# A change to a kernel

A Trainium2 kernel in Tile. Each change is traced through the code before it is run; then its result is given, and at the end why.

## The inputs

From the reference program:

~~~python
D_MODEL = 1024
BATCH = 1
SEQ = 1024
DEPTH = 1
PLE_DIM = 256
D_RG = D_MODEL // 2
RG_BLOCKS = 8
RG_BLOCK = D_RG // RG_BLOCKS
CONV_WIDTH = 4
RG_C = 8.0
D_HG = D_MODEL // 2
HG_HEAD_DIM = 128
HG_HEADS = D_HG // HG_HEAD_DIM
HG_CHUNK = 64
D_MIX = D_RG + D_HG
D_IN = 2 * D_RG + 4 * D_HG
EPS = 1e-6
DEPTH_2 = 2
CHUNK = 64
Q_BLOCK = 128
N_A = DEPTH_2 // 2
N_B = DEPTH_2 - N_A
ALPHA = (2.0 * DEPTH_2) ** 0.25
BETA = (8.0 * DEPTH_2) ** -0.25
A_HEAD_DIM = 64
A_HEADS = D_MODEL // A_HEAD_DIM
LORA_W = 64
LORA_A = 64
LORA_G = 128
GN_EPS = 64e-5
B_HEAD_DIM = 64
B_HEADS = D_MODEL // (2 * B_HEAD_DIM)
SUBLN_EPS = 1e-5
REL_BUCKETS = 32
REL_MAX_DIST = 128
D_FF = 4 * D_MODEL
LN_EPS = 1e-5
_drawn_inputs = setup_inputs
def setup_inputs(seed=0):
    out = dict(first_inputs(seed))
    for name, value in second_inputs(seed + 1).items():
        if name != "x":
            out[name + "_2"] = value
    return out
def setup_inputs(seed=0):
    import zlib
    import numpy as np
    out = dict(_drawn_inputs(seed))
    spreads = {}
    factors = {'rg_ba': 8.0,
     'rg_bx': 7.06,
     'hg_lb': 8.0,
     'ple_norm_w': 3.186,
     'b_ple_gate': 3.121,
     'a_w1_2': 8.0,
     'a_w2_2': 8.0,
     'a_a0_2': 7.095,
     'a_k_k_2': 6.255,
     'a_k_a_2': 5.414,
     'a_lnx_g_2': 5.913,
     'a_lnx_b_2': 8.0,
     'b_subln_g_2': 5.21}
    for name, (base, spread) in spreads.items():
        noise = np.random.default_rng([zlib.crc32(name.encode()), seed]).standard_normal(out[name].shape)
        drawn = base * np.exp(spread * noise) if base else spread * noise
        out[name] = __import__('jax').numpy.asarray(drawn.astype(out[name].dtype))
    for name, factor in factors.items():
        out[name] = (out[name] * factor).astype(out[name].dtype)
    return out
~~~

## The kernel

This version passes the check below. Parts that the changes do not touch are left out, as marked.

~~~python
import math
from contextlib import ExitStack
import concourse.bass as bass
from concourse import mybir
F32 = mybir.dt.float32
F32R = mybir.dt.float32r
I32 = mybir.dt.int32
AF = mybir.ActivationFunctionType
ALU = mybir.AluOpType
AX = mybir.AxisListType
PSUM = bass.MemoryType.PSUM
DRAM = bass.MemoryType.DRAM
P = 128
T = 1024
D = 1024
# ... lines 16 to 26 left out
def cols(j):
    return slice(j * P, j * P + P)
def half(h):
    return slice(h * H2, h * H2 + H2)
class Net:
# ... lines 32 to 35 left out
    def pool(self, ctx, name, bufs, side="left", space=None):
        kw = {} if space is None else {"space": space}
        if space is not DRAM:
            kw["reuse_waits"] = "tile"
        if space is None:
            kw["side"] = side
        return ctx.enter_context(self.tc.tile_pool(name=name, bufs=bufs, **kw))
# ... lines 43 to 66 left out
    def unit(self, wp, src, r0, nk, colstarts, width):
# ... lines 68 to 73 left out
        for i, c in enumerate(colstarts):
            for k0 in range(0, nk, kk):
# ... lines 76 to 78 left out
                s = slice(i * width, (i + 1) * width)
# ... lines 80 to 83 left out
        n = len(ks)
        for i, k in enumerate(ks):
            ah, al = wl(k)
            bh, bl = xr(k)
            nc.tensor.matmul(out=ps, lhsT=ah, rhs=bh, start=first and i == 0, stop=False)
            nc.tensor.matmul(out=ps, lhsT=ah, rhs=bl, start=False, stop=False)
            nc.tensor.matmul(out=ps, lhsT=al, rhs=bh, start=False, stop=last and i == n - 1)
    def transp(self, out, in_):
        p = in_.shape[0]
        b = in_.base_partition() if callable(in_.base_partition) else in_.base_partition
        self.nc.tensor.transpose(out, in_, self.ident[b : b + p, b : b + p])
    def tok_to_feat(self, pp, src, put):
        for g in range(2):
            ps = pp.tile([P, 512], F32, tag="ax", name="psT", bufs=self.axb)
            for i in range(4):
                self.transp(ps[:, cols(i)], src[:, cols(4 * g + i)])
            put(g, ps.rearrange("p (a b) -> p a b", a=4))
    def setup(self):
        nc, t, cp = self.nc, self.t, self.cp
        c = cp.tile([P, t["c_cst"].shape[1]], F32, name="cst")
        nc.scalar.dma_start(out=c, in_=t["c_cst"])
        self.ident = c[:, 0:128]
        self.glam = c[:, 128:256]
        self.wkvm = c[:, 256:384]
        self.bones = c[:, 384:512]
        self.sel2 = c[:, 512:514]
        self.epsc = c[:, 514:515]
        self.scan = c[:, 516:1028]
        rows1 = [("conv_w", 16), ("conv_b", 4), ("rg_ba", 4), ("rg_bx", 4), ("rg_lambda", 4), ("hg_lb", 8), ("hg_norm_w", 1)]
        rows2 = [("a_mu_2", 48), ("a_w0_2", 8), ("a_a0_2", 8), ("a_k_k_2", 8), ("a_k_a_2", 8), ("a_r_k_2", 8)]
        self.vec = {}
        with ExitStack() as ctx:
            sp = self.pool(ctx, "vs", 1)
            pp = self.pool(ctx, "vp", 2, space=PSUM)
            for i, rows in enumerate((rows1, rows2)):
                r = sp.tile([P, P], F32, name=f"vr{i}")
                nr = sum(n for _, n in rows)
                o = 0
                for name, n in rows:
                    a = t[name]
                    fl = a.rearrange(" ".join("abcd"[: len(a.shape)]) + " -> (" + " ".join("abcd"[: len(a.shape)]) + ")")
                    nc.gpsimd.dma_start(out=r[o : o + n, :], in_=fl.rearrange("(r p) -> r p", p=P))
                    o += n
                ps = pp.tile([P, P], F32, name="vps")
                self.transp(ps[:, :nr], r[:nr, :])
                v = cp.tile([P, nr], F32, name=f"vec{i}")
                nc.scalar.copy(out=v, in_=ps[:, :nr])
                o = 0
                for name, n in rows:
                    self.vec[name] = v[:, o : o + n]
                    o += n
    def stage1(self, yh, yl):
        nc, t = self.nc, self.t
        with ExitStack() as ctx:
            up = self.pool(ctx, "u", 1)
            uh = up.tile([P, NK, T], F32R, name="uh")
            ul = up.tile([P, NK, T], F32R, name="ul")
            wp = self.pool(ctx, "w1", 2)
            self.wraw = 2
            pp = self.pool(ctx, "ps1", 4, space=PSUM)
            with ExitStack() as c2:
                xp = self.pool(c2, "x1", 2)
                nw = self.rowvec(xp, t["norm_mix_w"][0], "nmw")
                for h in range(2):
                    ssq = xp.tile([P, 4], F32, name="ssq")
                    xs = []
                    for i in range(4):
                        m = 4 * h + i
                        x = xp.tile([P, D], F32, tag="x", name="x", bufs=4)
                        nc.sync.dma_start(out=x, in_=t["x"][0, m * P : m * P + P, :])
                        jk = xp.tile([P, D], F32, tag="junk", name="junk", bufs=1)
                        self.act(jk, x, AF.Square, accum_out=ssq[:, i : i + 1])
                        xs.append(x)
                    ms = xp.tile([P, 4], F32, name="ms")
                    self.ts(ms, ssq, 1.0 / D, ALU.mult, EPS, ALU.add)
                    rs = self.rsqrt(xp, ms, 4)
                    for i in range(4):
                        m = 4 * h + i
                        self.stt(xs[i], xs[i], rs[:, i : i + 1], nw, ALU.mult, ALU.mult)
                        def put(g, ps, m=m):
# ... lines 164 to 170 stand in the diff
                ("h", 0), ("h", 1), ("r", 0), ("h", 2), ("h", 3), ("r", 1),
            ]
            def colsof(u):
                if u[0] == "h":
                    return [1536 + u[1] * P, 1024 + u[1] * P, 2048 + u[1] * P, 2560 + u[1] * P]
                j = 2 * u[1]
                return [j * P, 512 + j * P, (j + 1) * P, 512 + (j + 1) * P]
            subs = []
            for u in units:
                for q, c in enumerate(colsof(u)):
                    subs.append((u, q, c))
            loaded = {}
            def load(i):
                if i < len(subs):
                    loaded[i] = self.unit(wp, t["w_in"][0], 0, NK, [subs[i][2]], P)
            load(0)
            load(1)
            load(2)
            st = {}
            for i, (u, part, c) in enumerate(subs):
                wh, wl = loaded.pop(i)
                pss = []
                for h in range(2):
                    ps = pp.tile([P, 512], F32, tag="mm", name="psmm")
                    self.mm3(
                        ps,
                        lambda k: (wh[:, k], wl[:, k]),
                        lambda k: (uh[:, k, half(h)], ul[:, k, half(h)]),
                        range(NK),
                    )
                    pss.append(ps)
                load(i + 3)
                if u[0] == "r":
                    j = 2 * u[1] + part // 2
                    if part % 2 == 0:
                        st = self.rg_x(wk, pp, j, pss)
                    else:
                        self.rg_g(wk, j, pss, st, yh, yl)
                elif part == 0:
                    st = self.gla_f(wk, pss)
                elif part == 1:
                    self.gla_q(wk, u[1], pss, st)
                elif part == 2:
                    self.gla_v(wk, pp, pss, st)
                else:
                    self.gla(wk, sm, pp, u[1], pss, st, yh, yl)
    def rg_setup(self, sm, gp):
        nc, t = self.nc, self.t
        lam = self.vec["rg_lambda"]
        cp = self.cp
        z = sm.tile([P, 4], F32, name="rga")
        e = sm.tile([P, 4], F32, name="rgb")
        p = sm.tile([P, 4], F32, name="rgc")
        self.ts(z, lam, -1.0, ALU.mult)
        self.tt(z, lam, z, ALU.max)
        self.act(e, z, AF.Exp, scale=-1.0)
        self.ts(z, e, 2.0, ALU.add)
        nc.vector.reciprocal(out=z, in_=z)
        self.tt(z, z, e, ALU.mult)
        self.tt(e, z, z, ALU.mult)
        terms = [2.0 / (2 * i + 1) for i in range(10)]
        nc.vector.memset(p, terms[-1])
        for c in terms[-2::-1]:
            self.tt(p, p, e, ALU.mult)
            self.ts(p, p, c, ALU.add)
        self.tt(p, p, z, ALU.mult)
        self.ts(z, lam, -1.0, ALU.mult, 0.0, ALU.max)
        self.tt(p, p, z, ALU.add)
        self.sp8 = cp.tile([P, 4], F32, name="sp8")
        self.nsp8 = cp.tile([P, 4], F32, name="nsp8")
        self.ts(self.sp8, p, 8.0, ALU.mult)
        self.ts(self.nsp8, p, -8.0, ALU.mult)
        hl = self.vec["hg_lb"]
        m = sm.tile([P, 4], F32, name="rgm")
        e0 = sm.tile([P, 8], F32, name="rge")
        self.tt(m, hl[:, 0:4], hl[:, 4:8], ALU.max)
        self.tt(e0[:, 0:4], hl[:, 0:4], m, ALU.subtract)
        self.tt(e0[:, 4:8], hl[:, 4:8], m, ALU.subtract)
        self.act(e0, e0, AF.Exp)
        self.lb = cp.tile([P, 4], F32, name="lb")
        self.oml = cp.tile([P, 4], F32, name="oml")
        self.tt(m, e0[:, 0:4], e0[:, 4:8], ALU.add)
        nc.vector.reciprocal(out=m, in_=m)
        self.tt(self.lb, e0[:, 0:4], m, ALU.mult)
        self.ts(self.oml, self.lb, -1.0, ALU.mult, 1.0, ALU.add)
        self.gw = {}
        for name in ("rg_wa", "rg_wx"):
            w = gp.tile([P, 4, P], F32, name=name)
            nc.gpsimd.memset(w, 0.0)
            for b in range(2):
                r = slice(64 * b, 64 * b + 64)
                nc.gpsimd.dma_start(
                    out=w[r, :, r], in_=t[name][0].rearrange("(j b) i o -> b i j o", b=2)[b]
                )
            self.gw[name] = w
    def rg_x(self, wk, pp, j, pss):
        nc = self.nc
        cw, cb = self.vec["conv_w"], self.vec["conv_b"]
        prev_x = None
        st = []
        for h in range(2):
            cx = wk.tile([P, 516], F32, tag="cx", name="cx", bufs=2)
            if h == 0:
                nc.vector.memset(cx[:, 0:4], 0.0)
            else:
# ... lines 276 to 282 stand in the diff
            pr = pp.tile([P, 512], F32, tag="ax", name="pr")
# ... lines 284 to 292 stand in the diff
        return st
    def rg_g(self, wk, j, pss, st, yh, yl):
# ... lines 295 to 311 stand in the diff
            as_.append(a)
        prev_h = None
        for h in range(2):
            (r, g), th, sg = st[h], ths[h], sgs[h]
            self.act(th, th, AF.Sqrt)
            if h == 0:
                nc.vector.memset(th[:, 0:1], 1.0)
            self.tt(g, g, th, ALU.mult)
            nc.vector.tensor_tensor_scan(
                out=r, data0=as_[h], data1=g, initial=0.0 if h == 0 else prev_h[:, 511:512], op0=ALU.mult, op1=ALU.add
            )
            prev_h = r
            self.tt(sg, r, sg, ALU.mult)
            self.split(yh[:, j, half(h)], yl[:, j, half(h)], sg)
    def gla_f(self, wk, pss):
# ... lines 327 to 333 stand in the diff
    def gla_q(self, wk, hd, pss, st):
        nc = self.nc
# ... lines 336 to 342 stand in the diff
        for s in st["s"]:
# ... lines 344 to 350 stand in the diff
            self.tt(qe, qe, s, ALU.mult)
            self.stt(ke, ke, self.oml[:, hd : hd + 1], b, ALU.mult, ALU.mult)
# ... lines 353 to 364 stand in the diff
        nc = self.nc
# ... lines 366 to 378 stand in the diff
            )
# ... lines 380 to 403 stand in the diff
                else:
                    self.stt(Sn, S, eb[:, 64 * c + 63 : 64 * c + 64], d, ALU.mult, ALU.add)
                S = Sn
            po = pp.tile([P, 512], F32, tag="ax", name="po")
            for m in range(4):
                o = po[:, cols(m)]
                nc.tensor.matmul(out=o, lhsT=sc[:, cols(m)], rhs=vk[:, cols(m)], start=True, stop=False, skip_group_check=True)
                for b in range(2):
                    s0 = states[2 * m + b]
                    if s0 is None:
# ... lines 414 to 420 stand in the diff
            self.ts(ss, ss, 1.0 / P, ALU.mult, EPS, ALU.add)
            rs = self.rsqrt(sm, ss, 4)
            self.tt(
                sq.rearrange("p (m n) -> p m n", m=4), po.rearrange("p (m n) -> p m n", m=4),
                rs.unsqueeze(2).to_broadcast([P, 4, P]), ALU.mult,
            )
            py = pp.tile([P, 512], F32, tag="ax", name="py")
            for m in range(4):
                self.transp(py[:, cols(m)], sq[:, cols(m)])
            self.stt(gs, py, self.vec["hg_norm_w"], gs, ALU.mult, ALU.mult)
            self.split(yh[:, 4 + hd, half(h)], yl[:, 4 + hd, half(h)], gs)
    def stage2(self, yh, yl, xf, x1d):
        nc, t = self.nc, self.t
        with ExitStack() as ctx:
            wp = self.pool(ctx, "w2", 2)
            self.wraw = 2
            rp = self.pool(ctx, "r2", 1)
            wk = self.pool(ctx, "wk2", 2)
            pp = self.pool(ctx, "ps2", 4, space=PSUM)
            X = []
            for m in range(NT):
                x = rp.tile([P, D], F32, name=f"x{m}")
                nc.sync.dma_start(out=x, in_=t["x"][0, m * P : m * P + P, :])
                X.append(x)
            nw = rp.tile([P, D], F32, tag="nw", name="nw")
            nc.sync.dma_start(out=nw, in_=t["ple_norm_w"][0].partition_broadcast(P))
            pt = rp.tile([P, 2, T], F32, name="pt")
            for m in range(NT):
                pm = wk.tile([P, 256], F32, tag="pm", name="pm", bufs=1)
                nc.sync.dma_start(out=pm, in_=t["p"][0, 0, m * P : m * P + P, :])
                ps = pp.tile([P, 512], F32, tag="ax", name="psp")
                for i in range(2):
                    self.transp(ps[:, cols(i)], pm[:, cols(i)])
                nc.scalar.copy(out=pt[:, :, cols(m)], in_=ps[:, :256].rearrange("p (a b) -> p a b", a=2))
            def act(k):
                return yh[:, k, cols(m)], yl[:, k, cols(m)]
            for q in range(4):
                c = slice(256 * q, 256 * q + 256)
                wh, wl = self.unit(wp, t["w_out"][0], 0, NK, [256 * q], 256)
                for m in range(NT):
                    ps = pp.tile([P, 512], F32, tag="mm", name="psm")[:, :256]
                    self.mm3(ps, act, lambda k: (wh[:, k], wl[:, k]), range(NK))
                    self.tt(X[m][:, c], X[m][:, c], ps, ALU.add)
                    if q < 3:
                        continue
                    hn = self.rms(wk, X[m], nw)
                    def put(g, ps, m=m):
                        self.split(yh[:, 4 * g : 4 * g + 4, cols(m)], yl[:, 4 * g : 4 * g + 4, cols(m)], ps)
                    self.tok_to_feat(pp, hn, put)
            fw = rp.tile([P, D], F32, tag="nw", name="fw")
            nc.sync.dma_start(out=fw, in_=t["final_norm_w"].partition_broadcast(P))
            for q in range(4):
                c = slice(256 * q, 256 * q + 256)
                wh, wl = self.unit(wp, t["w_ple_gate"][0], 0, NK, [256 * q], 256)
                wpl = wk.tile([P, 2, 256], F32, tag="wpl", name="wpl")
                nc.sync.dma_start(out=wpl, in_=t["w_ple_proj"][0][:, c].rearrange("(k p) f -> p k f", p=P))
                bg = wk.tile([P, 256], F32, tag="bg", name="bg")
                nc.sync.dma_start(out=bg, in_=t["b_ple_gate"][0][c].partition_broadcast(P))
                for m in range(NT):
                    ps = pp.tile([P, 512], F32, tag="mm", name="psg")[:, :256]
                    self.mm3(ps, act, lambda k: (wh[:, k], wl[:, k]), range(NK))
                    pq = pp.tile([P, 512], F32, tag="ax", name="pq")[:, :256]
                    for k in range(2):
                        nc.tensor.matmul(out=pq, lhsT=pt[:, k, cols(m)], rhs=wpl[:, k], start=k == 0, stop=k == 1)
                    g = wk.tile([P, 256], F32, tag="g", name="g")
                    self.tt(g, ps, bg, ALU.add)
                    self.act(g, g, AF.Sigmoid)
                    self.tt(g, pq, g, ALU.mult)
                    self.tt(X[m][:, c], X[m][:, c], g, ALU.add)
                    if q < 3:
                        continue
                    x1 = self.rms(wk, X[m], fw)
                    nc.sync.dma_start(out=x1d[m * P : m * P + P, :], in_=x1)
                    self.to_xf(pp, x1, xf, m)
    def to_xf(self, pp, x1, xf, m):
        def put(g, ps):
            self.nc.scalar.copy(out=xf[:, 4 * g : 4 * g + 4, 1 + m * P : 1 + m * P + P], in_=ps)
        self.tok_to_feat(pp, x1, put)
    def rms(self, wk, x, w):
        r = wk.tile([P, D], F32, tag="rms", name="rmsx", bufs=1)
# ... lines 501 to 518 left out
    def stage3a(self, cx, xf, abd, vd, wkv):
        nc, t = self.nc, self.t
        with ExitStack() as ctx:
# ... lines 522 to 557 left out
                x = wk.tile([P, H2], F32, tag="wk", name="mx")
# ... lines 559 to 564 left out
            def lora_w(nm, lo, n):
                raw = wp.tile([P, NK, P], F32, tag="wr", name="lraw", bufs=2)
                src = t[nm][0].rearrange("(k p) f -> p k f", p=P)
# ... lines 568 to 577 left out
            def steps_mix(i, h, dst):
                return [lambda k=k: dst.append(mix1(i, k, h * H2, "m")) for k in range(NK)]
            def steps_v(h, xv):
                t0 = h * H2
                st = {}
                def step(nh, q):
                    if q == 0:
                        st["ps"] = [pp.tile([P, 512], F32, tag="ax", name="psv") for _ in range(4)]
                    ps = st["ps"]
                    wh, wl = self.unit(wp, t["a_w_v_2"][0], 2 * q * P, 2, [512 * nh], 512)
                    for m in range(4):
                        self.mm3(
                            ps[m],
                            lambda k: (xv[2 * q + k][0][:, cols(m)], xv[2 * q + k][1][:, cols(m)]),
# ... lines 592 to 594 left out
                            v = wk.tile([P, 512], F32, tag="wk", name="v")
# ... lines 596 to 602 left out
            def dense(nm, f, x):
                wh, wl = self.unit(wp, t[nm][0], 0, NK, [f * P], P)
# ... lines 605 to 607 left out
            def steps_k(xk, ks, n16):
                st = {}
                def step(f):
# ... lines 611 to 616 left out
                    sq = wk.tile([P, 512], F32, tag="wk", name="sq")
                    self.act(sq, p, AF.Square, scale=self.vec["a_k_k_2"][:, f : f + 1])
                    nc.tensor.matmul(out=pn, lhsT=h16[:, f], rhs=sq, start=f == 0, stop=f == NK - 1)
                    ks.append(kr)
                    if f == NK - 1:
                        s = wk.tile([P, 512], F32, tag="wk", name="s16")[:16]
                        self.ts(s, pn, 1e-24, ALU.max)
                        y = wk.tile([P, 512], F32, tag="wk", name="y16")[:16]
                        a = wk.tile([P, 512], F32, tag="wk", name="a16")[:16]
                        self.newton(y, a, s)
                        n16.append(y)
                return [lambda f=f: step(f) for f in range(NK)]
            def steps_wa(h, out):
                st = {}
                def step(i, k):
# ... lines 632 to 637 left out
                    if i == 1 and k == NK - 1:
                        x = wk.tile([P, H2], F32, tag="wk", name="sx")
                        self.act(x[0:64], ps[0:64], AF.Tanh)
                        nc.scalar.copy(out=x[64:128], in_=ps[64:128])
                        th = lp.tile([P, H2], F32R, tag="th", name="th")
                        tl = lp.tile([P, H2], F32R, tag="tl", name="tl")
                        self.split(th, tl, x)
                        out.extend((th, tl))
# ... lines 646 to 654 left out
                        g = wk.tile([P, H2], F32, tag="wk", name="g")
# ... lines 656 to 658 left out
            def steps_r(h, xr, ks, n16, la):
                tail = []
                def step(f):
# ... lines 662 to 666 left out
                    if f < NK:
                        tail.append(self.time_mix(wk, f, h, pr, ks[f], ps, cst, abd))
# ... lines 669 to 686 left out
            solve = w.solve(0, lambda name: pp.tile([P, 512], F32, tag="ax", name=name))
            sides = [[] for _ in range(NK + 2)]
            for i, z in enumerate(solve["scores"]):
                sides[i // 2].append(z)
            sides[2].append(solve["start"])
            for u, z in enumerate(solve["subs"]):
                sides[4 + u // 7].append(z)
            sides[9].append(solve["finish"])
# ... lines 695 to 705 left out
    def time_mix_pe(self, pp, f, n16, la, cst):
        nc = self.nc
        th, tl = la
        w2h, w2l = cst["w2"]
        ps = []
        for b in range(2):
            r = slice(64 * b, 64 * b + 64)
            p = pp.tile([P, 512], F32, tag="sm", name="psl2", bufs=1)
            nc.tensor.matmul(out=p, lhsT=w2h[r, cols(f)], rhs=th[r], start=True, stop=False)
            nc.tensor.matmul(out=p, lhsT=w2h[r, cols(f)], rhs=tl[r], start=False, stop=False)
            nc.tensor.matmul(out=p, lhsT=w2l[r, cols(f)], rhs=th[r], start=False, stop=True)
            ps.append(p)
# ... lines 718 to 720 left out
    def time_mix(self, wk, f, h, pr, kr, ps, cst, abd):
# ... lines 722 to 724 left out
        def tmp(name):
            return wk.tile([P, 512], F32, tag="wk", name=name)
        def v3(x):
            return x.rearrange("p (c n) -> p c n", n=64)
        fc = slice(f, f + 1)
        sg = tmp("sg")
        self.sigmoid(sg, pw, hv[:, 0, fc])
        ta = tmp("ta")
        self.act(ta, pa, AF.Tanh, scale=0.5, bias=hv[:, 1, fc])
        kk = tmp("kk")
        self.stt(kk, kr, self.vec["a_k_k_2"][:, fc], pn, ALU.mult, ALU.mult)
        cs = tmp("cs")
        art = wk.tile([P, 8, 2, 64], F32, tag="ab", name="art", bufs=2)
        bkt = wk.tile([P, 8, 2, 64], F32, tag="ab", name="bkt", bufs=2)
        nc.vector.tensor_tensor_scan(out=cs, data0=self.scan, data1=sg, initial=0.0, op0=ALU.mult, op1=ALU.add)
# ... lines 740 to 742 left out
        ip = sg
        self.act(ip, cs, AF.Exp, scale=WDEC)
        nc.scalar.copy(out=self.pc[:, f, 8 * h : 8 * h + 8], in_=pt[:, :, 64])
        aa, rr, bb, kt = art[:, :, 0], art[:, :, 1], bkt[:, :, 0], bkt[:, :, 1]
# ... lines 747 to 751 left out
        self.tt(kt, v3(ta), v3(ip), ALU.mult)
        self.tt(rr, v3(pr), pt[:, :, 1:65], ALU.mult)
        pd = ip
        self.tt(v3(pd), rr, kt, ALU.mult)
        for n, x in enumerate((art, bkt)):
            nc.sync.dma_start(out=abd[n, f * P : f * P + P, 8 * h : 8 * h + 8], in_=x)
        return f, h, pd, cst
    def time_mix_bonus(self, pp, f, h, pd, cst):
        nc = self.nc
        pb = pp.tile([P, 512], F32, tag="sm", name="pb", bufs=1)
        for m in range(4):
            nc.tensor.matmul(out=pb[:, 2 * m : 2 * m + 2], lhsT=pd[:, cols(m)], rhs=cst["rk"][:, f], start=True, stop=True)
# ... lines 764 to 793 left out
            S = qp.tile([P, 8, 64], F32, tag="S", name="S")
# ... lines 795 to 842 left out
    def wkv_load(self, gp, c, abd):
        nc = self.nc
        ars = tuple(gp.tile([P, 8, P], F32, tag=f"ar{b}", name="ar", bufs=3) for b in range(2))
        lo, hi = slice(0, 64), slice(64, 128)
# ... lines 847 to 852 left out
        for a in range(2):
            o = slice(64 - 64 * a, 128 - 64 * a)
# ... lines 855 to 857 left out
    def wkv_values(self, qp, c, vd):
        keys = (slice(0, 64), slice(64, 128))
        sv, uv = [], []
        for b in range(2):
# ... lines 862 to 866 left out
            sv.append(x[:, 0])
            uv.append(x[:, 1])
        return sv, uv
    def wkv_prepare(self, bank, gp, c, load, out):
        nc = self.nc
        ars, bk = load
        keys = (slice(0, 64), slice(64, 128))
        m = self.wkvm.unsqueeze(1).to_broadcast([P, 4, P])
        out["ars"], out["grs"] = ars, [None, None]
        def gram(b, q):
# ... lines 877 to 882 left out
            for jj in range(4):
                j = 4 * q + jj
                nc.tensor.matmul(out=ps[:, cols(jj)], lhsT=bk[:, j], rhs=ars[b][:, j], start=True, stop=True)
            p3 = ps.rearrange("p (j n) -> p j n", j=4)
            js = slice(4 * q, 4 * q + 4)
            self.tt(ars[b][vr, js, ac], p3[vr, :, ac], m[vr, :, 0:64], ALU.mult)
            self.tt(gr[:, js], p3[:, :, rc], m[:, :, 64:128], ALU.mult)
        def turn(g):
# ... lines 891 to 895 left out
            for i in range(4):
                self.transp(pt[:, cols(i)], bk[:, 4 * g + i])
# ... lines 898 to 905 left out
    def wkv_chunk(self, qp, pp, c, i, prep, xt, S, y, vs, zs, fill):
        nc = self.nc
        ars, grs, bts = prep["ars"], prep["grs"], prep["bts"]
        keys = (slice(0, 64), slice(64, 128))
# ... lines 910 to 919 left out
        for b in range(2):
# ... lines 921 to 928 left out
            zy.append(pz)
# ... lines 930 to 938 left out
        pd = pp.tile([P, 512], F32, tag="ud", name="pds", bufs=1)
        for b in range(2):
            for j in range(8):
                nc.tensor.matmul(
                    out=pd[keys[b], 64 * j : 64 * j + 64], lhsT=bts[b][:, j], rhs=uv[b][:, j], start=True, stop=True
                )
        Sn = qp.tile([P, 8, 64], F32, tag="S", name="S")
        self.tt(Sn, j3(pd), S, ALU.add)
# ... lines 947 to 958 left out
    def wkv_out(self, ep, qp, bank, m, y, lg, lb, g2h, g2l, vd, yod):
# ... lines 960 to 965 left out
        def stats():
# ... lines 967 to 980 left out
            sq = ep.tile([P, D], F32, tag="e2", name="esq", bufs=1)
            self.act(sq, y, AF.Square)
            va = qp.tile([P, 16], F32, tag="va", name="va")
            nc.vector.tensor_reduce(out=va, in_=h3(sq), axis=AX.X, op=ALU.add)
            self.ts(va, va, 1.0 / 64, ALU.mult, GN_EPS, ALU.add)
            st["rs"] = self.rsqrt(qp, va, 16)
        def apply():
# ... lines 988 to 991 left out
            for g in range(2):
                ps = bank("pgate")
                self.mm3(
                    ps, lambda k: (self.sgh[:, cols(m)], self.sgl[:, cols(m)]),
# ... lines 996 to 1010 left out
    def to_feat(self, pp, x, fx, m):
        xh, xl = fx
        def put(q, ps):
            self.split(xh[:, 4 * q : 4 * q + 4, cols(m)], xl[:, 4 * q : 4 * q + 4, cols(m)], ps)
# ... lines 1015 to 1019 left out
    def tail(self, X, fx, wp, srcd, w, resd, ln1, w1, w2, ln2, outd, feats):
# ... lines 1021 to 1025 left out
        with ExitStack() as ctx:
# ... lines 1027 to 1030 left out
            def rows(ap, nm):
                r = wk.tile([P, D], F32, tag="ln" + nm, name="ln" + nm, bufs=1)
# ... lines 1033 to 1042 left out
            def outer(m, q, us, nk, act, first):
                cs = slice(256 * q, 256 * q + 256)
# ... lines 1045 to 1050 left out
            def feat(k, m):
                return xh[:, k, cols(m)], xl[:, k, cols(m)]
# ... lines 1053 to 1086 left out
            def down(c, m, q, u):
                outer(m, q, [u], 4, lambda k: (hid[c, k][0][:, cols(m)], hid[c, k][1][:, cols(m)]), c == 0)
# ... lines 1089 to 1154 left out
    def attn_block(self, qp, K, kqd, qb):
        nc = self.nc
        lo, hi = slice(0, 64), slice(64, 128)
        v = [d.rearrange("(s p) t -> p s t", p=64)[:, :, cols(qb)] for d in kqd]
        kt, c0 = K[min(qb // 2, 2)]
        o = slice(qb * P - c0, qb * P - c0 + P)
        qa = qp.tile([P, 16, P], F32R, tag="qa", name="qa")
        qc = qp.tile([P, 16, P], F32R, tag="qc", name="qc")
        for s in (slice(0, 8), slice(8, 16)):
            for dst, src in (
                (kt[lo, s, o], v[0]), (kt[hi, s, o], v[1]), (qa[lo, s], v[2]),
# ... lines 1166 to 1169 left out
    def attention(self, c2, fx, wp, stripd, kqd, od):
        nc, t = self.nc, self.t
        xh, xl = fx
        with ExitStack() as ctx:
# ... lines 1174 to 1178 left out
            for src, d, sc in ((t["b_w_kv_2"], 0, 1.0), (t["b_w_q_2"][0], 2, 0.125)):
                for u in range(8):
                    wh, wl = self.unit(wp, src, 0, NK, [P * u], P)
                    for h in range(2):
# ... lines 1183 to 1188 left out
                        self.act(oh, ps, AF.Copy, scale=sc)
                        ol = wk.tile([P, 512], F32R, tag="ol", name="okql")
                        self.stt(ol, ps, sc, oh.bitcast(F32), ALU.mult, ALU.subtract)
# ... lines 1192 to 1194 left out
            K = [(kp.tile([P, 16, 256], F32R, name="k0"), 0)]
            qps = [self.pool(ctx, "qst0", 1, side="right")]
            first = self.attn_block(qps[0], K, kqd, 0)
            for q in range(4):
                us = [self.unit(wp, t["b_w_kv_2"], H2 * n, 4, [D + 256 * q], 256) for n in range(2)]
                for m in range(NT):
                    ps = pp.tile([P, 512], F32, tag="mm", name="psv")[:, :256]
                    self.mm3(
                        ps, lambda k: (xh[:, k, cols(m)], xl[:, k, cols(m)]),
# ... lines 1204 to 1208 left out
            K.append((kq.tile([P, 16, 256], F32R, name="k1"), 256))
            K.append((kq.tile([P, 16, 512], F32R, name="k2"), 512))
            qps.append(self.pool(ctx, "qst1", 1))
            self.attn_blocks(ctx, V, K, qps, kqd, first, od)
    def attn_blocks(self, ctx, V, K, qps, kqd, first, od):
        nc = self.nc
        wk = self.pool(ctx, "wkq", 2)
        pp = self.pool(ctx, "psq", 2, space=PSUM)
        qs, Os, ss = {0: first}, {}, {}
        def scores(ps, qb, j, s):
# ... lines 1219 to 1222 left out
            for kt, c0 in K:
                n = min(nk - c0, kt.shape[2])
# ... lines 1225 to 1229 left out
                nc.tensor.matmul(out=o, lhsT=qa[:, sub], rhs=kt[:, sub, :n], start=True, stop=False, skip_group_check=True)
                nc.tensor.matmul(out=o, lhsT=qc[:, sub], rhs=kt[:, sub, :n], start=False, stop=far, skip_group_check=True)
# ... lines 1232 to 1234 left out
                r = slice(b0 - nk + 256, c0 + n - nk + 256)
                nc.tensor.matmul(out=o, lhsT=self.identr, rhs=self.bh[:, j, r], start=False, stop=False, skip_group_check=True)
                nc.tensor.matmul(out=o, lhsT=self.identr, rhs=self.bl[:, j, r], start=False, stop=True, skip_group_check=True)
        def weights(qb, j):
# ... lines 1239 to 1248 left out
            else:
                pss = []
                for s in range(2):
# ... lines 1252 to 1254 left out
                    pss.append(ps)
            for s in range(2):
                e = wk.tile([P, T], F32, tag="e", name="e", bufs=6)[:, :nk]
                self.act(e, pss[s], AF.Exp, bias=mx[:, s : s + 1], accum_out=sm[:, s : s + 1])
                es.append(e)
            return es, sm
        def combine(qb, j, es, sm):
# ... lines 1262 to 1266 left out
            for g in range(0, qb + 1, 4):
                n = min(4, qb + 1 - g)
                pT = pp.tile([P, 512], F32, tag="t", name="pT")
                for i in range(n):
                    self.transp(pT[:, cols(i)], es[0][:, cols(g + i)])
                nc.scalar.copy(out=pt[:, g : g + n], in_=pT[:, : n * P].rearrange("p (a b) -> p a b", b=P))
            return pt, r
        def values(qb, j, pt, r):
# ... lines 1275 to 1278 left out
            for kb in range(qb + 1):
                nc.tensor.matmul(out=po, lhsT=pt[:, kb], rhs=V[kb][:, cols(j)], start=kb == 0, stop=kb == qb)
            o = Os[qb][:, cols(j)]
            self.act(o, po, AF.Copy, scale=r[:, 0:1])
            sq = wk.tile([P, P], F32, tag="osq", name="osq")
            self.act(sq, o, AF.Square, accum_out=ss[qb][:, j : j + 1])
        def norm(qb):
# ... lines 1286 to 1288 left out
            for j in range(8):
                self.stt(O[:, cols(j)], O[:, cols(j)], rs[:, j : j + 1], self.subg, ALU.mult, ALU.mult)
# ... lines 1291 to 1356 left out
class Wkv:
    GQ = 4
    def __init__(self, net, sp, abd, sad, sxd, snd):
        self.net, self.nc, self.sp, self.abd = net, net.nc, sp, abd
        self.sad, self.sxd, self.snd = sad, sxd, snd
        self.keys = (slice(0, 64), slice(64, 128))
        self.lo = (slice(0, 32), slice(64, 96))
        self.hi = (slice(32, 64), slice(96, 128))
        self.off, self.x = {}, {}
    def solve(self, q, bank):
# ... lines 1367 to 1372 left out
        def scores(i):
# ... lines 1374 to 1388 left out
            for b in range(2):
                for r, t in ((lo[b], slice(0, 32)), (hi[b], slice(32, 64))):
# ... lines 1391 to 1467 left out
    same = (i[:, None] // 64) == (i[None, :] // 64)
# ... lines 1469 to 1509 left out
~~~

## The check

Each version is built for the chip and then run in the instruction-level simulator with its race detector on. The run must end, and the outputs must be finite and agree with the reference within bounds. A version can fail by a data race, a semaphore race, a deadlock, NaN or inf, wrong values, a read of memory that it has not written, or a refusal by the build. The simulator fills memory that was never written with NaN and refuses most reads of bytes that still belong to an earlier tile. Tile gives a tile its slot at its first write; tiles of one tag take their slots in the order in which the code first writes them, while other ready work may be reordered; a deadlock over slots is found when the kernel is built.

## Change 1, to the kernel above

~~~diff
--- before.py
+++ after.py
@@ -164,7 +164,7 @@
                             self.split(uh[:, 4 * g : 4 * g + 4, cols(m)], ul[:, 4 * g : 4 * g + 4, cols(m)], ps)
                         self.tok_to_feat(pp, xs[i], put)
             ctx2 = ctx
-            wk = self.pool(ctx2, "wk1", 18)
+            wk = self.pool(ctx2, "wk1", 3)
             sm = self.pool(ctx2, "sm1", 2)
             self.rg_setup(sm, self.pool(ctx2, "gw", 1))
             units = [
@@ -276,7 +276,7 @@
                 nc.scalar.copy(out=cx[:, 1:4], in_=prev_x[:, 513:516])
             nc.scalar.copy(out=cx[:, 4:516], in_=pss[h])
             prev_x = cx
-            y = wk.tile([P, 512], F32, tag="wk", name="cv")
+            y = wk.tile([P, 512], F32, tag="tmp", name="cv", bufs=3)
             self.ts(y, cx[:, 4:516], cw[:, 12 + j : 13 + j], ALU.mult, cb[:, j : j + 1], ALU.add)
             for tap in range(3):
                 self.stt(y, cx[:, 1 + tap : 513 + tap], cw[:, 4 * tap + j : 4 * tap + j + 1], y, ALU.mult, ALU.add)
@@ -284,9 +284,9 @@
             nc.tensor.matmul(out=pr, lhsT=self.gw["rg_wa"][:, j], rhs=y, start=True, stop=True)
             pi = pp.tile([P, 512], F32, tag="ax", name="pi")
             nc.tensor.matmul(out=pi, lhsT=self.gw["rg_wx"][:, j], rhs=y, start=True, stop=True)
-            r = wk.tile([P, 512], F32, tag="wk", name="r")
+            r = wk.tile([P, 512], F32, tag="s", name="r", bufs=4)
             self.act(r, pr, AF.Sigmoid, bias=self.vec["rg_ba"][:, j : j + 1])
-            g = wk.tile([P, 512], F32, tag="wk", name="gi")
+            g = wk.tile([P, 512], F32, tag="ke", name="gi", bufs=4)
             self.act(g, pi, AF.Sigmoid, bias=self.vec["rg_bx"][:, j : j + 1])
             self.tt(g, g, y, ALU.mult)
             st.append((r, g))
@@ -295,17 +295,17 @@
         nc = self.nc
         sgs, ths, as_ = [], [], []
         for h in range(2):
-            sg = wk.tile([P, 512], F32, tag="wk", name="sg")
+            sg = wk.tile([P, 512], F32, tag="gs", name="sg", bufs=2)
             self.act(sg, pss[h], AF.Sigmoid)
             self.tt(sg, pss[h], sg, ALU.mult)
             sgs.append(sg)
         for h in range(2):
-            th = wk.tile([P, 512], F32, tag="wk", name="th")
+            th = wk.tile([P, 512], F32, tag="qe", name="th", bufs=3)
             self.act(th, st[h][0], AF.Tanh, scale=self.sp8[:, j : j + 1])
             ths.append(th)
         for h in range(2):
             r, th = st[h][0], ths[h]
-            a = wk.tile([P, 512], F32, tag="wk", name="a")
+            a = wk.tile([P, 512], F32, tag="vk", name="a", bufs=2)
             self.act(a, r, AF.Exp, scale=self.nsp8[:, j : j + 1])
             self.act(r, a, AF.Square)
             self.stt(th, r, 1.0, th, ALU.add, ALU.mult)
@@ -327,7 +327,7 @@
         st = {"s": [], "ke": []}
         for h in range(2):
             for nm, sc in (("s", 1.0), ("ke", -1.0)):
-                x = wk.tile([P, 512], F32, tag="wk", name=nm)
+                x = wk.tile([P, 512], F32, tag=nm, name=nm, bufs=4)
                 self.act(x, pss[h], AF.Sigmoid, scale=sc)
                 st[nm].append(x)
         return st
@@ -336,7 +336,7 @@
         st["qe"] = []
         for h in range(2):
             q, s = pss[h], st["s"][h]
-            qe = wk.tile([P, 512], F32, tag="wk", name="qe")
+            qe = wk.tile([P, 512], F32, tag="qe", name="qe", bufs=3)
             self.act(qe, q, AF.Sigmoid)
             self.stt(qe, q, P ** -0.5, qe, ALU.mult, ALU.mult)
             st["qe"].append(qe)
@@ -344,7 +344,7 @@
             self.act(s, s, AF.Ln, scale=self.oml[:, hd : hd + 1], bias=self.lb[:, hd : hd + 1])
         for h in range(2):
             s, ke, qe = st["s"][h], st["ke"][h], st["qe"][h]
-            b = wk.tile([P, 512], F32, tag="wk", name="b")
+            b = wk.tile([P, 512], F32, tag="tmp", name="b", bufs=3)
             nc.vector.tensor_tensor_scan(out=b, data0=self.scan, data1=s, initial=0.0, op0=ALU.mult, op1=ALU.add)
             self.act(s, b, AF.Exp)
             self.act(b, b, AF.Exp, scale=-1.0)
@@ -353,12 +353,12 @@
     def gla_v(self, wk, pp, pss, st):
         st["vk"] = []
         for h in range(2):
-            vt = wk.tile([P, 512], F32, tag="wk", name="vt")
+            vt = wk.tile([P, 512], F32, tag="tmp", name="vt", bufs=3)
             self.nc.scalar.copy(out=vt, in_=pss[h])
             pv = pp.tile([P, 512], F32, tag="ax", name="pv")
             for m in range(4):
                 self.transp(pv[:, cols(m)], vt[:, cols(m)])
-            vk = wk.tile([P, 512], F32, tag="wk", name="vk")
+            vk = wk.tile([P, 512], F32, tag="vk", name="vk", bufs=2)
             self.nc.scalar.copy(out=vk, in_=pv)
             st["vk"].append(vk)
     def gla(self, wk, sm, pp, hd, pss, st, yh, yl):
@@ -366,13 +366,13 @@
         S = None
         gss = []
         for h in range(2):
-            gs = wk.tile([P, 512], F32, tag="wk", name="gs")
+            gs = wk.tile([P, 512], F32, tag="gs", name="gs", bufs=2)
             self.act(gs, pss[h], AF.Sigmoid)
             self.tt(gs, pss[h], gs, ALU.mult)
             gss.append(gs)
         for h in range(2):
             gs, vk, qe, ke, eb = gss[h], st["vk"][h], st["qe"][h], st["ke"][h], st["s"][h]
-            kd = wk.tile([P, 512], F32, tag="wk", name="kd")
+            kd = wk.tile([P, 512], F32, tag="tmp", name="kd", bufs=3)
             self.tt(
                 kd.rearrange("p (c n) -> p c n", n=64), ke.rearrange("p (c n) -> p c n", n=64),
                 eb.rearrange("p (c n) -> p c n", n=64)[:, :, 63:64].to_broadcast([P, 8, 64]), ALU.mult,
@@ -380,24 +380,26 @@
             pk = pp.tile([P, 512], F32, tag="ax", name="pk")
             for m in range(4):
                 self.transp(pk[:, cols(m)], kd[:, cols(m)])
-            kt = wk.tile([P, 512], F32, tag="wk", name="kt")
+            kt = wk.tile([P, 512], F32, tag="tmp", name="kt", bufs=3)
             nc.scalar.copy(out=kt, in_=pk)
             psc = pp.tile([P, 512], F32, tag="ax", name="psc")
             for m in range(4):
                 nc.tensor.matmul(out=psc[:, cols(m)], lhsT=ke[:, cols(m)], rhs=qe[:, cols(m)], start=True, stop=True)
-            sc = wk.tile([P, 512], F32, tag="wk", name="sc")
+            sc = wk.tile([P, 512], F32, tag="tmp", name="sc", bufs=3)
             self.tt(
                 sc.rearrange("p (m n) -> p m n", m=4), psc.rearrange("p (m n) -> p m n", m=4),
                 self.glam.unsqueeze(1).to_broadcast([P, 4, P]), ALU.mult,
             )
+            pds = []
+            for c in range(8):
+                m, r = c // 2, slice(64 * (c % 2), 64 * (c % 2) + 64)
+                if c % 4 == 0:
+                    pds.append(pp.tile([P, 512], F32, tag="ax", name="pd"))
+                nc.tensor.matmul(out=pds[-1][:, cols(c % 4)], lhsT=kt[r, cols(m)], rhs=vk[r, cols(m)], start=True, stop=True)
             states = []
             for c in range(8):
                 states.append(S)
-                m, r = c // 2, slice(64 * (c % 2), 64 * (c % 2) + 64)
-                if c % 4 == 0:
-                    pd = pp.tile([P, 512], F32, tag="ax", name="pd")
-                d = pd[:, cols(c % 4)]
-                nc.tensor.matmul(out=d, lhsT=kt[r, cols(m)], rhs=vk[r, cols(m)], start=True, stop=True)
+                d = pds[c // 4][:, cols(c % 4)]
                 Sn = sm.tile([P, P], F32, tag="S", name="S", bufs=10)
                 if S is None:
                     nc.vector.tensor_copy(Sn, d)
@@ -414,7 +416,7 @@
                         continue
                     q = qe[:, m * P + 64 * b : m * P + 64 * b + 64]
                     nc.tensor.matmul(out=o[64 * b : 64 * b + 64], lhsT=q, rhs=s0, start=False, stop=b == 1, skip_group_check=True)
-            sq = wk.tile([P, 512], F32, tag="wk", name="sq")
+            sq = wk.tile([P, 512], F32, tag="tmp", name="sq", bufs=3)
             self.act(sq, po, AF.Square)
             ss = sm.tile([P, 4], F32, name="gss")
             nc.vector.tensor_reduce(out=ss, in_=sq.rearrange("p (m n) -> p m n", m=4), axis=AX.X, op=ALU.add)
~~~

### Trace

1. The diff, hunk by hunk.
- Pool `wk1`: default bufs 18 becomes 3.
- `rg_x`: `cv` moves to tag "tmp" (3), `r` to "s" (4), `gi` to "ke" (4).
- `rg_g`: `sg` to "gs" (2), `th` to "qe" (3), `a` to "vk" (2).
- `gla_f`: tags "s" and "ke" (4 each).
- `gla_q`: `qe` to "qe" (3), `b` to "tmp".
- `gla_v`: `vt` to "tmp", `vk` to "vk" (2).
- `gla`: `gs` to "gs" (2); `kd`, `kt`, `sc` to "tmp".
- `gla`: the eight state matmuls leave the state loop for a loop of their own over `pds`, PSUM tag "ax".
- `gla`: `sq` to "tmp".

2. SBUF space. Each tile is [128, 512] fp32, 2 KiB a partition. Before: 18 slots. After: tmp 3 + s 4 + ke 4 + gs 2 + qe 3 + vk 2 = 18 slots, the same 36 KiB. `cx` keeps `bufs=2`. Every printed use of one tag gives the same bufs: "tmp" 3, "s" 4, "ke" 4, "gs" 2, "qe" 3, "vk" 2. Other tiles of `wk` could stand in the left-out lines of `split` and `unit`; `split` takes no pool and `unit` takes `wp`.

3. Tag "tmp", 3 slots. Can more than three be needed at once? In `gla`, h=0: `kd` is last read by `self.transp(pk[:, cols(m)], kd[:, cols(m)])`; `kt` is written from `pk`; `sc` from `psc`. That is three tiles. `sq` is the fourth, written by `self.act(sq, po, AF.Square)`, by which point `kd` is dead and `kt` has been read by the state matmuls. For h=1, `kd` needs a slot: `kd`, `kt` and `sc` of h=0 all have their last readers earlier in the code, and none of those readers depends on h=1. `cv` dies at `self.tt(g, g, y, ALU.mult)`, `b` at `self.stt(ke, ke, ..., b, ...)`, `vt` at its transposes. The peak is three, so "tmp" never waits on later code.

4. Tags that live across calls. Unit order: h0, h1, r0, h2, h3, r1.
- "s", "ke": `gla_f` writes two of each, last read in `gla` (`eb[:, 64 * c + 63 : 64 * c + 64]`, and `lhsT=ke[...]`). `rg_x` writes two `r` and two `gi`, last read in `rg_g` of the same j. Two live per unit, four slots. `prev_h[:, 511:512]` reads the h=0 `r`, which is still one of the two.
- "qe": two `qe` per head, or two `th` per `rg_g`; three slots.
- "vk": two `vk` from `gla_v`, read to the end of `gla`. The next writer is the next unit's `gla_v` or `a` in `rg_g`, later in code than all those reads. Two `a` are read by the two scans in the same call. Two slots are exactly enough.
- "gs": two per `gla` or `rg_g`, each last read by `self.split(...)` in the same call. Again exactly two.
Each new tile waits only on readers written earlier in the code, so no cycle over SBUF slots arises.

5. PSUM tag "ax". `ps1` has bufs 4, tags "mm" and "ax", a bank each: 8 banks. In `gla` the order of "ax" tiles is `pk`, `psc`, `pds[0]`, `pds[1]`, `po`, `py`. `pk` dies at `nc.scalar.copy(out=kt, in_=pk)`, `psc` at the `sc` product. The two `pds` are live together now, which takes two of four slots. `po` and `py` follow after the state loop has read `pds`. No deadlock here either.

6. The hoisted loop by hand. `lhsT=kt[r, cols(m)]`, `rhs=vk[r, cols(m)]`, 64 contraction rows, output 128 partitions by 128 fp32 columns.
- c=0: m=0, r=0:64, new tile `pds[0]`, columns 0:128.
- c=1: m=0, r=64:128, `pds[0]`, columns 128:256.
- c=2: m=1, r=0:64, `pds[0]`, columns 256:384.
- c=4: m=2, r=0:64, new tile `pds[1]`, columns 0:128.
- c=7: m=3, r=64:128, `pds[1]`, columns 384:512.
The read `d = pds[c // 4][:, cols(c % 4)]` matches the write for every c: c=5 reads `pds[1]` columns 128:256, written at c=5. Each matmul has `start=True, stop=True` on its own columns, so cleared written-bits do no harm. `m` and `r` are not used in the state loop any more, and `for m in range(4)` rebinds `m` afterwards. The values are the same if the writes land safely.

7. Do the writes land safely? The Trainium skill, TensorE: Matmul & The Clock Gate, states that the row tile of a matmul follows the partition where its operands start, and that matmuls in distinct row groups run concurrently, a few nanoseconds apart. So c=0 is the row tile at 0 and c=1 the row tile at 64. Both write bank `pds[0]`, all four quadrants. The Trainium skill, PSUM — Partial Sum Buffer, states that different row tiles cannot access one bank at the same time, that software must synchronise them, and that such a pair raises a collision error. Start and end in program order does not keep them from overlapping.

8. What separated them before? In the old loop each matmul was followed by a VectorE read of its `d`: `nc.vector.tensor_copy(Sn, d)` or `self.stt(Sn, S, eb[...], d, ...)`. Tile serialises accesses of two engines to one bank of a tensor. The chain was matmul c, VectorE read c, matmul c+1, each link a semaphore, so matmul c+1 began only after matmul c had completed. The change removes the VectorE read from between the matmuls, and those waits go with it.

9. What orders them now? Between c=0 and c=1 stands no instruction. Their columns are disjoint, so there is no write-after-write on bytes. Their inputs `kt` and `vk` are already complete for c=0. Two TensorE instructions get queue order only from Tile, which does not cover different row tiles in one bank. The pairs (0,1), (1,2), (2,3), (4,5), (5,6), (6,7) are all unordered; (3,4) is safe, being in two banks. This is a PSUM bank conflict on every schedule, first in unit ("h", 0), h=0.

10. Neighbours. The matmul before c=0 writes `psc`, another tile and bank. The `po` matmuls after c=7 use 128 rows and another bank. `time_mix_pe` gives each 64-row tile its own PSUM tile, consistent with the rule. The VectorE reads of `pds` now follow all four writes of the bank and are ordered by Tile.

11. Weighing. Space is unchanged, and the slot counts close for every tag, with "vk", "gs" and "tmp" at their peak exactly. The fault is the hoisted matmul loop: alternating row tiles write one bank back to back with no semaphore. The forecast is a data race in the form of a PSUM bank conflict at c=0 and c=1 of the first head. A refusal of the same pair at build time is the lesser possibility.

Verdict before the run: it fails with a data race (chance of passing: 12 in 100).

### Result

The version failed with a data race.

~~~text
PsumBankConflict: PSUM bank conflict (core 0): PE WRITE(pd_686) and the earlier PE WRITE(pd_686) both use PSUM bank 0, partitions 0-31, and nothing orders them: the earlier instruction is PE instruction #280 and engine PE is only synchronized with PE instructions through #270. PSUM collision: two Tensor Engine matmuls from different row tiles (stationary operands at SBUF partitions 0 and 64, tiling mode 64x128) write the same PSUM bank quadrant (partitions 0-127 and 0-127) without ordering. The PE array runs different row tiles of one tiling mode concurrently; on trn2 this is NRT error 1004 (PSUM_COLLISION) at 4 or more fp32 columns per matmul and silently wrong sums at 1-2 columns.
Prior Instruction I-687 :  PE Matmult wait:S[Activation_49]>=53 out=[dt.float32@pd_686_set:[[512, 128], [1, 128]]] in=[dt.float32@vk_597_set:[[512, 64], [1, 128]], dt.float32@kt_677_set:[[512, 64], [1, 128]]] start_tensor_calc=True stop_tensor_calc=True tile_size=(64, 128) tile_position=(0, 0) 
Current Instruction I-688 :  PE Matmult out=[dt.float32@pd_686_set+128:[[512, 128], [1, 128]]] in=[dt.float32@vk_597_set+32768:[[512, 64], [1, 128]], dt.float32@kt_677_set+32768:[[512, 64], [1, 128]]] start_tensor_calc=True stop_tensor_calc=True tile_size=(64, 128) tile_position=(64, 0) 
~~~

## Trying a fix

Steps 7 to 9 found this fault. I-687 at tile position (0, 0) and I-688 at (64, 0) are c=0 and c=1, both writing pd_686 in bank 0 unordered. The repair gives each row tile its own PSUM tile and keeps the hoisted loop.

~~~diff
--- before.py
+++ after.py
@@ -391,14 +391,12 @@
                 self.glam.unsqueeze(1).to_broadcast([P, 4, P]), ALU.mult,
             )
-            pds = []
+            pds = [pp.tile([P, 512], F32, tag="ax", name="pd") for _ in range(2)]
             for c in range(8):
                 m, r = c // 2, slice(64 * (c % 2), 64 * (c % 2) + 64)
-                if c % 4 == 0:
-                    pds.append(pp.tile([P, 512], F32, tag="ax", name="pd"))
-                nc.tensor.matmul(out=pds[-1][:, cols(c % 4)], lhsT=kt[r, cols(m)], rhs=vk[r, cols(m)], start=True, stop=True)
+                nc.tensor.matmul(out=pds[c % 2][:, cols(m)], lhsT=kt[r, cols(m)], rhs=vk[r, cols(m)], start=True, stop=True)
             states = []
             for c in range(8):
                 states.append(S)
-                d = pds[c // 4][:, cols(c % 4)]
+                d = pds[c % 2][:, cols(c // 2)]
                 Sn = sm.tile([P, P], F32, tag="S", name="S", bufs=10)
                 if S is None:
~~~

Even c now writes only pds[0] from row tile 0 and odd c only pds[1] from row tile 64, so no bank sees two row tiles. Four blocks of 128 columns fill each tile, and the read uses the same index. The "ax" count stays two live of four. The remaining risk is a fault that the first run stopped too early to reach; the counts of the new SBUF tags close in code order. Chance of passing: 90 in 100.

The patched version passed the check.

The run confirms that splitting the state outputs by row tile removes the conflict and that the retagged slots suffice; the patched version was not run on a chip. The patch cures the fault: even and odd c now write different live banks, with no wait added. It keeps the hoisted loop, the two PSUM tiles and every tag of the change. The printed lines show no other place to mend.

## Why change 1 failed

Different row tiles of one tiling mode run concurrently and may not write one PSUM bank and quadrant without synchronisation, even on disjoint columns. The rule comes from the message and from the Trainium skill, PSUM — Partial Sum Buffer. Before the change, the VectorE read of `d` between two matmuls into one bank chained them. A chip would be harmed too: by that page, 128 fp32 columns is past the four at which error 1004 is raised (not run on a chip).

The trace in hindsight. Steps 7 to 9 decided it, naming c=0 and c=1 and the lost VectorE read. Step 3 miscounts "tmp" without harm: `kt` is copied from `pk`, which needs the transposes that are the last readers of `kd`, so `kd`, `kt` and `sc` are never all live together. In code order two slots would do, and the "tmp" at its peak exactly of step 11 is an overcount. Step 8 says that every matmul c+1 waited for the read of c; between c=3 and c=4, in two banks, the bank rule asks for no such wait, as step 9 allows.

Step 2 rested on left-out lines of `split` and `unit`, and step 8 on Tile's bank ordering, which the original pass and the missing wait on the second matmul support. The message does not name the head; the first head is likely. It reports only the first pair; the other five of step 9 were not run to a report.

The patch touches no pool tag, so the pass of the patched version shows that the slots of steps 2 to 5 suffice, though not that any tag is at its exact peak. The refusal at build time did not occur.

To carry over. When matmuls are hoisted away from the reads that stood between them, list the operand start partition, the output bank and the output quadrants of the matmuls that no wait separates any longer, neighbours or not. Where different row tiles of one tiling mode write one bank and quadrant, they need an ordering wait or an explicit drain, or separate PSUM tiles that are live together.
